# A change to a kernel

A Trainium2 kernel in raw Bass. Each change is traced through the code before it is run; then its result is given, and at the end why.

## The inputs

From the reference program:

~~~python
D_MODEL = 1024
BATCH = 1
SEQ = 512
DEPTH = 2
GRID_W = 64
CTX_LEN = 256
N_MIXERS = 4
KIND_POOL = 0
KIND_CONV = 1
KIND_MLA = 2
KIND_DIFF = 3
ATTN_KINDS = (KIND_MLA, KIND_DIFF)
Q_BLOCK = 128
ROPE_BASE = 10000.0
NORM_EPS = 1e-6
D_FF = 4 * D_MODEL
POOL_WINDOWS = (2, 4, 8, 16)
POOL_GROUP = D_MODEL // len(POOL_WINDOWS)
CONV_WIDTH = 3
MLA_HEADS = D_MODEL // 128
MLA_NOPE = 128
MLA_ROPE = 64
MLA_V = 128
MLA_Q_LORA = 3 * D_MODEL // 8
MLA_KV_LORA = D_MODEL // 4
MLA_SCALE = (MLA_NOPE + MLA_ROPE) ** -0.5
DIFF_HEADS = D_MODEL // 128
DIFF_HEAD_DIM = D_MODEL // (2 * DIFF_HEADS)
DIFF_SCALE = DIFF_HEAD_DIM ** -0.5
kernel_name = "hybrid_interleaved_diffusion_trunk"
_drawn_inputs = setup_inputs
def setup_inputs(seed: int = 0) -> dict:
    key = jax.random.key(seed)
    k = jax.random.split(key, 24)
    def nrm(i, shape, scale):
        return jax.random.normal(k[i], shape, jnp.float32) * scale
    n_pool = len(range(KIND_POOL, DEPTH, N_MIXERS))
    n_conv = len(range(KIND_CONV, DEPTH, N_MIXERS))
    n_mla = len(range(KIND_MLA, DEPTH, N_MIXERS))
    n_diff = len(range(KIND_DIFF, DEPTH, N_MIXERS))
    D = D_MODEL
    return dict(
        x=nrm(0, (BATCH, SEQ, D), 1.0),
        c=nrm(1, (BATCH, D), 1.0),
        ctx=nrm(2, (BATCH, CTX_LEN, D), 1.0),
        c_ctx=nrm(3, (D,), 1.0),
        ada_w=nrm(4, (DEPTH, D, 6 * D), 0.5 * D ** -0.5),
        ada_b=nrm(5, (DEPTH, 6 * D), 0.02),
        norm_g=1.0 + nrm(6, (DEPTH, 4, D), 0.05),
        ffn_w1=nrm(7, (DEPTH, D, D_FF), D ** -0.5),
        ffn_w2=nrm(8, (DEPTH, D_FF, D), D_FF ** -0.5),
        pool_w=nrm(9, (n_pool, len(POOL_WINDOWS), POOL_GROUP, POOL_GROUP), POOL_GROUP ** -0.5),
        pool_scale=1.0 + nrm(10, (n_pool, D), 0.1),
        conv_in_w=nrm(11, (n_conv, D, 3 * D), D ** -0.5),
        conv_w=nrm(12, (n_conv, CONV_WIDTH, D), CONV_WIDTH ** -0.5),
        conv_out_w=nrm(13, (n_conv, D, D), D ** -0.5),
        mla_w_down=nrm(14, (n_mla, D, MLA_Q_LORA + MLA_KV_LORA + MLA_ROPE), D ** -0.5),
        mla_g_q=1.0 + nrm(15, (n_mla, MLA_Q_LORA), 0.05),
        mla_g_kv=1.0 + nrm(16, (n_mla, MLA_KV_LORA), 0.05),
        mla_w_uq=nrm(17, (n_mla, MLA_Q_LORA, MLA_HEADS * (MLA_NOPE + MLA_ROPE)), MLA_Q_LORA ** -0.5),
        mla_w_ukv=nrm(18, (n_mla, MLA_KV_LORA, MLA_HEADS * (MLA_NOPE + MLA_V)), MLA_KV_LORA ** -0.5),
        mla_w_o=nrm(19, (n_mla, MLA_HEADS * MLA_V, D), (MLA_HEADS * MLA_V) ** -0.5),
        diff_w_qkv=nrm(20, (n_diff, D, 3 * D), D ** -0.5),
        diff_lambda=nrm(21, (n_diff, 4, DIFF_HEAD_DIM), 0.1),
        diff_g_subln=1.0 + nrm(22, (n_diff, 2 * DIFF_HEAD_DIM), 0.05),
        diff_w_o=nrm(23, (n_diff, D, D), D ** -0.5),
    )
def setup_inputs(seed=0):
    import zlib
    import numpy as np
    out = dict(_drawn_inputs(seed))
    spreads = {}
    factors = {}
    for name, (base, spread) in spreads.items():
        noise = np.random.default_rng([zlib.crc32(name.encode()), seed]).standard_normal(out[name].shape)
        drawn = base * np.exp(spread * noise) if base else spread * noise
        out[name] = __import__('jax').numpy.asarray(drawn.astype(out[name].dtype))
    for name, factor in factors.items():
        out[name] = (out[name] * factor).astype(out[name].dtype)
    return out
~~~

## The kernel

This version passes the check below. Parts that the changes do not touch are left out, as marked.

~~~python
from contextlib import ExitStack
import concourse.bass as bass
from concourse import mybir
F32 = mybir.dt.float32
F32R = mybir.dt.float32r
ALU = mybir.AluOpType
ACT = mybir.ActivationFunctionType
P = 128
D = 1024
NC = D // P
T = 512
NT = T // P
FF = 4096
EPS = 1e-6
WINDOWS = (2, 4, 8, 16)
GROUP = D // len(WINDOWS)
UK, UN = 4, 512
BANKS = UN // P
QUARTERS = 4
QF = FF // QUARTERS
Q_UNITS = 8
POOL_U = 0
FFN_U = (1, 1 + 4 * Q_UNITS + 16)
CONV_U = 1 + 4 * Q_UNITS
OUT_U = CONV_U + 12
UNITS = FFN_U[1] + 4 * Q_UNITS
RAW_SLOTS = 2
CV_GROUPS = (0, 1, 3, 4)
CV_COLS = (0, 256, 128, 384)
SHIFT_M, SCALE_M, GATE_M, SHIFT_F, SCALE_F, GATE_F = range(6)
FIRST_SEGS = (SCALE_M, SHIFT_M, GATE_M, SCALE_F, SHIFT_F)
LATER_SEGS = 7
ADA_SLOTS = 3
ADA_FIRST = len(FIRST_SEGS) * NC
ADA_DVE = 3 * NC
ADA_Q = 2 * LATER_SEGS
LOOP_Q = QUARTERS - 1
LAST_STEPS = (3, 3, 3, 3, 2, 0, 0, 0)
ADA_ORDER = (*range(2 * NC), *range(ADA_DVE, ADA_DVE + 4), *range(2 * NC, ADA_DVE), *range(ADA_DVE + 4, ADA_FIRST))
Y_SLOTS = 2
ORDER_SLOTS = (0, 1, 2, 5, 6) + tuple(i % 5 if i < 4 * NC else i % 3 for i in range(5, ADA_FIRST))
FIRST_SLOTS = tuple(ORDER_SLOTS[ADA_ORDER.index(a)] for a in range(ADA_FIRST))
V_ADA_B = 0
V_NORM_G = 2 * 6 * NC
V_POOL = V_NORM_G + 2 * 4 * NC
V_CONV = V_POOL + NC
V_C = V_CONV + 3 * NC
V_END = V_C + NC
R_BANK, R2_BANK, Y_BANK, XV_BANK = 6, 5, (0, 7, 7, 7), (1, 4, 4)
ADA_STEPS = (4, 4, 4, 6, 7, 8, 10, 12, 16)
ROW_BANKS = (6, 3)
def trunk(nc, x, c, ada_w, ada_b, norm_g, ffn_w1, ffn_w2, pool_w, pool_scale, conv_in_w, conv_w, conv_out_w, out):
    with ExitStack() as ctx:
        def sb(name, shape, dt=F32):
            return ctx.enter_context(nc.sbuf_tensor(name, shape, dt))
        def sem(name):
            return ctx.enter_context(nc.semaphore(name))
# ... lines 58 to 67 left out
        ada_sum = sb("ada_sum", [P, LATER_SEGS, D])
# ... lines 69 to 73 left out
        silu_t = sb("silu_t", [P, 4, NC])
# ... lines 75 to 79 left out
        ones = sb("ones", [P, P])
# ... lines 81 to 84 left out
        ps = ctx.enter_context(nc.psum_tensor("ps", [P, 8, T], F32))
# ... lines 86 to 89 left out
        diag_x = work[:, 0, 1, :].rearrange("p (j q) -> p j q", j=NT)
        xn_tok = ada_sum[:, 3:7, :]
        h_pool = work[:, :, 2, :]
        x_squares = work[:, :, 2, :]
        bands = sums[:, :, :].rearrange("p a t -> p (a t)").rearrange("p (g t) -> p g t", g=len(WINDOWS))
        ends = [work[:, e, 1, :].rearrange("p (g t) -> p g t", g=len(WINDOWS)) for e in range(2)]
        ada_row = ada_sum[0:1, 3:5, :]
        def ada_slot(a):
            s = FIRST_SLOTS[a]
            if s >= 5:
                return y[:, 2 * s - 6:2 * s - 4, :].rearrange("p a t -> p (a t)")
            return ada_raw[:, s, :] if s < ADA_SLOTS else raw[:, 1, (s - ADA_SLOTS) * D:(s - ADA_SLOTS + 1) * D]
        def ada_value(a):
            return 16 * ORDER_SLOTS[:ADA_ORDER.index(a) + 1].count(FIRST_SLOTS[a])
        flat = ada_sum[:, :, :].rearrange("p s d -> p (s d)")
# ... lines 105 to 109 left out
        ada_in = [sem(f"ada_in{s}") for s in range(max(FIRST_SLOTS) + 1)]
        consts_ready, ident_zero, eps_ready = sem("consts_ready"), sem("ident_zero"), sem("eps_ready")
        vec_turned, vec_ready = sem("vec_turned"), sem("vec_ready")
        exp_ready, silu_step = sem("exp_ready"), sem("silu_step")
        x_turned, x_copied = sem("x_turned"), sem("x_copied")
        w_hi_ready, w_lo_ready, w_lo_by_pool = sem("w_hi_ready"), sem("w_lo_ready"), sem("w_lo_by_pool")
        unit_done, bank_done = sem("unit_done"), sem("bank_done")
        ada_used, ada_cols, mod_step, mod_ready, sums_zero = sem("ada_used"), sem("ada_cols"), sem("mod_step"), sem("mod_ready"), sem("sums_zero")
        bands_step, bands_ready = sem("bands_step"), sem("bands_ready")
        xn_ready, xn_turned, windowed, window_copied = sem("xn_ready"), sem("xn_turned"), sem("windowed"), sem("window_copied")
        ada_rows, row_copied = sem("ada_rows"), sem("row_copied")
        mean_scale = sem("mean_scale")
        pool_mean, pool_h, pool_diff = sem("pool_mean"), sem("pool_h"), sem("pool_diff")
        relu_done, hid_hi, hid_sq, hid_lo = sem("relu_done"), sem("hid_hi"), sem("hid_sq"), sem("hid_lo")
        y_zero, y_sum, pool_gate_ready = sem("y_zero"), sem("y_sum"), sem("pool_gate_ready")
        y_sq, v_ready, v_sq = sem("y_sq"), sem("v_ready"), sem("v_sq")
        yy_added, xv_ready, xv_added, x_sq = sem("yy_added"), sem("xv_ready"), sem("xv_added"), sem("x_sq")
        yy_cols, xv_cols, xx_step, xx_ready = sem("yy_cols"), sem("xv_cols"), sem("xx_step"), sem("xx_ready")
        rms_ready, rcp_ready, diag_ready, bcast_done = sem("rms_ready"), sem("rcp_ready"), sem("diag_ready"), sem("bcast_done")
# ... lines 129 to 136 left out
        def pair(u):
            return (u - 1) // 2
        def unit_wait(eng, first, pairs):
            if first:
                eng.wait_ge(unit_done, pairs + 1)
            else:
                eng.wait_ge(bank_done, NC + BANKS * (pairs + 1))
        def raw_value(u):
            n = 0
            for v in range(u % 2, u + 1, 2):
                n += 32 if CONV_U <= v < OUT_U and (v - CONV_U) // 2 in CV_GROUPS else 16
            return n
        def col(base, chunk):
            return vec[:, base + chunk:base + chunk + 1]
        GATES = ((0, 2), (0, 5), (1, 2), (1, 5))
        INPUTS = ((0, 3), (1, 0), (1, 3))
        VECTORS = ((0, 0, SCALE_M, 0), (1, 0, SHIFT_M, 1),
                   (2, 0, GATE_M, 5),
                   (None, 0, SCALE_F, 2), (None, 0, SHIFT_F, 7),
                   (0, 0, GATE_F, 0),
                   (1, 1, SHIFT_M, 1), (2, 1, SCALE_M, 2), (3, 1, GATE_M, 3),
                   (4, 1, SHIFT_F, 1), (5, 1, SCALE_F, 2), (6, 1, GATE_F, 3))
        AT_BOUNDARY = ((3, 4, None), (6, 7, 8), (9, 10, 11))
        GATE_MADE = (3, 6, 9, 12)
        INPUT_MADE = (5, 8, 11)
        SECOND = (None, CONV_U + 1, FFN_U[1] + 1)
        def add_wait(eng, sem_x, value):
            if isinstance(value, int) and value <= 0:
                return
            eng.wait_ge(sem_x, value)
        def split_wait(eng, u, q=0):
            eng.wait_ge(w_lo_ready, q * Q_UNITS + (u + 1))
        def ada_landed(i, last):
            n = [FIRST_SLOTS.count(s) for s in range(ADA_SLOTS)]
            if last:
                return 16 * (n[i % 3] + (LOOP_Q * LATER_SEGS if i % 3 < 2 else 0) + i // 3 + 1)
            return 16 * (n[i % 2] + i // 2 + 1)
        def last_units(j):
            at = sum(LAST_STEPS[:j])
            return range(at, at + LAST_STEPS[j])
        def raw_cols(slot, cols=slice(0, UN)):
            return raw[:, slot, :].rearrange("p (k n) -> p k n", k=UK)[:, :, cols]
        def w_rows(w):
            return w.rearrange("(k p) n -> p k n", p=P)
        @block.sync
        def _(sp):
            sp.dma_start(vec_rows[0:V_NORM_G, 0, :], ada_b.rearrange("l (r p) -> (l r) p", p=P)).then_inc(vec_in, 16)
            at = 0
            for v, n in ((norm_g.rearrange("l g (r p) -> (l g r) p", p=P), V_POOL - V_NORM_G),
                         (pool_scale.rearrange("l (r p) -> (l r) p", p=P), NC),
                         (conv_w.rearrange("l w (r p) -> (l w r) p", p=P), 3 * NC),
                         (c.rearrange("l (r p) -> (l r) p", p=P), NC)):
                sp.dma_start(vec_rows[at:at + n, 1, :], v).then_inc(vec_in, 16)
                at += n
            for j in range(NT):
                sp.dma_start(x_tok[:, j, :], x[0, j * P:(j + 1) * P, :]).then_inc(x_in[j], 16)
            def load_ada(i):
                a = ADA_ORDER[i]
                if ORDER_SLOTS[i] in ORDER_SLOTS[:i]:
                    before = ADA_ORDER[max(b for b in range(i) if ORDER_SLOTS[b] == ORDER_SLOTS[i])]
                    if before >= ADA_DVE:
                        sp.wait_ge(ada_rows, before - ADA_DVE + 1)
                    else:
                        sp.wait_ge(ada_used, before + 1)
                seg, k = FIRST_SEGS[a // NC], a % NC
                sp.dma_start(ada_slot(a), ada_w[0, k * P:(k + 1) * P, seg * D:(seg + 1) * D]).then_inc(ada_in[FIRST_SLOTS[a]], 16)
            def load_mlp(layer, q, j):
                u = FFN_U[layer] + j
                if u > 1 or not isinstance(q, int):
                    sp.wait_ge(w_lo_ready, q * Q_UNITS + (u - 1))
                if j < 4:
                    src = ffn_w1[layer, (j % 2) * UK * P:(j % 2 + 1) * UK * P,
                                 bass.ds(q * QF + (j // 2) * UN, UN)]
                else:
                    src = ffn_w2[layer, bass.ds(q * QF + (j % 2) * UK * P, UK * P),
                                 (j // 2 - 2) * UN:(j // 2 - 1) * UN]
                sp.dma_start(raw_cols(u % 2), w_rows(src)).then_inc(raw_in[u % 2], 16)
            for a in range(ADA_SLOTS + Y_SLOTS):
                load_ada(a)
            sp.wait_ge(x_turned, NC)
            sp.wait_ge(x_sq, NT)
            sp.wait_ge(xn_ready, NT)
            for a in range(ADA_SLOTS + Y_SLOTS, 2 * NC):
                load_ada(a)
            sp.dma_start(raw[:, 0, :].rearrange("p (g n) -> p g n", g=2 * len(WINDOWS)),
                         pool_w[0].rearrange("g (k p) n -> p (g k) n", p=P)).then_inc(raw_in[0], 16)
            for a in range(2 * NC, 4 * NC + 2):
                load_ada(a)
            sp.wait_ge(ada_rows, max(a for a in ADA_ORDER[:4 * NC] if FIRST_SLOTS[a] >= ADA_SLOTS) - ADA_DVE + 1)
            load_mlp(0, 0, 0)
            for a in range(4 * NC + 2, ADA_FIRST):
                load_ada(a)
            with sp.Fori(0, LOOP_Q) as q:
                for j in range(1, Q_UNITS):
                    load_mlp(0, q, j)
                load_mlp(0, q + 1, 0)
            for j in range(1, Q_UNITS):
                load_mlp(0, LOOP_Q, j)
            for u in range(CONV_U, FFN_U[1]):
                split_wait(sp, u - 2)
                if u < OUT_U:
                    g, kk = (u - CONV_U) // 2, (u - CONV_U) % 2
# ... lines 239 to 244 left out
                    else:
                        n = (g // 3) * UN
                        sp.dma_start(raw_cols(u % 2), w_rows(rows[:, n:n + UN])).then_inc(raw_in[u % 2], 16)
                else:
                    g, kk = (u - OUT_U) // 2, (u - OUT_U) % 2
# ... lines 250 to 254 left out
            for half in range(2):
                for j in range(NT):
                    sp.wait_ge(out_made, half * NT + j + 1)
                    sp.dma_start(out[0, j * P:(j + 1) * P, half * T:(half + 1) * T],
                                 x_tok[:, j, half * T:(half + 1) * T]).then_inc(out_done, 16)
            sp.wait_ge(out_done, 16 * 2 * NT)
        @block.tensor
        def _(pe):
            def multiply(u, q, hi, lo, chunks, need, rows_first=False, cols=None):
                first = (u - 1) % 2 == 0
                banks = [BANKS * (pair(u) % 2) + m for m in range(BANKS)]
                cols = cols or [m * P for m in range(BANKS)]
                split_wait(pe, u, q)
                def products(kk, m):
                    n = kk * UN + cols[m]
                    a, b = w_hi[:, u % 2, n:n + P], w_lo[:, u % 2, n:n + P]
                    o = ps[:, banks[m], :]
                    nc.tensor.matmul(o, a, hi[:, chunks[kk], :], start=first and kk == 0, stop=False)
                    nc.tensor.matmul(o, a, lo[:, chunks[kk], :], start=False, stop=False)
                    return nc.tensor.matmul(o, b, hi[:, chunks[kk], :], start=False, stop=not first and kk == UK - 1)
# ... lines 275 to 289 left out
            def mlp_unit(layer, q, j):
                u = FFN_U[layer] + j
                half = UK * (j % 2)
                chunks = [half + kk for kk in range(UK)]
                if j < 4:
                    multiply(u, q, in_hi, in_lo, chunks,
                             lambda kk, n=NC * (1 + 2 * layer) + half: pe.wait_ge(h_lo, n + kk + 1), rows_first=j == 1)
                else:
                    multiply(u, q, mid_hi, mid_lo, chunks,
                             lambda kk, n=layer * QUARTERS * NC + half: pe.wait_ge(hid_lo, q * NC + (n + kk + 1)))
            def stat_cols(bank, at, src):
                for j in range(NT):
                    mm = nc.tensor.matmul(ps[:, bank, at + j:at + j + 1], src[:, j * P:(j + 1) * P], ones[:, 0:1],
                                          start=True, stop=True)
                return mm
            def broadcast(k):
                pe.wait_ge(diag_ready, k)
                nc.tensor.matmul(ps[:, R_BANK if k % 2 else R2_BANK, :], ones[:, :], diag_y if k % 2 else diag_x,
                                 start=True, stop=True).then_inc(bcast_done, 1)
            def reduce_vector(i):
                s, _, _, bank = VECTORS[i]
                if s is None:
                    pe.wait_ge(row_copied, 2 * (i - 3) + 2)
                    for m in range(NC):
                        mm = nc.tensor.matmul(ps[:, bank, m:m + 1], ada_row[:, i - 3, m * P:(m + 1) * P], ones[0:1, 0:1],
                                              start=True, stop=True)
                    mm.then_inc(ada_cols, 1)
                    return
                pe.wait_ge(ada_used, NC * (i + 1) if i < 3 else ADA_DVE + QUARTERS * ADA_Q)
                for m in range(NC):
                    mm = nc.tensor.matmul(ps[:, bank, m:m + 1], ada_sum[:, s, m * P:(m + 1) * P], ones[:, 0:1],
                                          start=True, stop=True)
                mm.then_inc(ada_cols, 1)
            def ada_unit(a):
                i, k = a // NC - 3, a % NC
                pe.wait_ge(ada_in[FIRST_SLOTS[a]], ada_value(a))
                for half in range(2):
                    mm = nc.tensor.matmul(ps[0:1, ROW_BANKS[i] + half, :], silu_t[:, 3, k:k + 1],
                                          ada_slot(a)[:, half * T:(half + 1) * T], start=k == 0, stop=k == NC - 1)
                mm.then_inc(ada_rows, 1)
            def keep_warm(bank, count):
                for _ in range(count):
                    nc.tensor.matmul(ps[:, bank, 0:P], ones[:, :], ident[:, :], start=True, stop=True)
            def boundary(b):
                if b in (1, 2):
                    if b == 1:
                        pe.wait_ge(y_sum, NC * (QUARTERS - 1) + 4)
                    else:
                        pe.wait_ge(v_ready, NC * b + 4)
                    for i in AT_BOUNDARY[b]:
                        reduce_vector(i)
                    pe.wait_ge(mod_ready, 6 * b - 3 * (b - 1))
                    keep_warm(0, 0)
                pe.wait_ge(v_ready, NC * (b + 1))
                pe.wait_ge(yy_added, (NC - 1) * (b + 1))
                stat_cols(Y_BANK[b], 0, sums[:, 0, :]).then_inc(yy_cols, 1)
                pe.wait_ge(xv_added, (NC - 1) * (b + 1))
                stat_cols(XV_BANK[b], 0, sums[:, 1, :])
                stat_cols(XV_BANK[b], NT, sums[:, 2, :]).then_inc(xv_cols, 1)
                broadcast(2 * b + 1)
                if b == 0:
                    reduce_vector(4)
                else:
                    keep_warm(0, 8)
                broadcast(2 * b + 2)
                keep_warm(0 if b else 3, 8 if b else 8)
            def turn_block(bank, src, half, j):
                for i in range(NC // 2):
                    tr = nc.tensor.transpose(ps[:, bank, i * P:(i + 1) * P], src[:, half * NC // 2 + i, j * P:(j + 1) * P], ident[:, :])
                return tr
            def result():
                pe.wait_ge(y_sum, NC * (2 * QUARTERS - 1) + 4)
                for j in range(NT):
                    turn_block(j, xs, 0, j).then_inc(x_back, 1)
# ... lines 364 to 366 left out
                for half in range(2):
                    for j in range(NT):
# ... lines 369 to 372 left out
                        elif j == Y_BANK[3] - NT:
                            pe.wait_ge(rms_ready, 8)
                        turn_block(NT + j, y, half, j).then_inc(out_turned, 1)
            pe.wait_ge(consts_ready, 2)
            pe.wait_ge(vec_in, 16 * 5)
# ... lines 378 to 390 left out
            for n in range(NC):
# ... lines 392 to 394 left out
                for j in range(NT):
# ... lines 396 to 401 left out
                    for i, (src, table) in enumerate(parts):
                        mm = nc.tensor.matmul(ps[:, 6 + n % 2, j * P:(j + 1) * P], xn_tok[:, src, n * P:(n + 1) * P], table,
                                              start=i == 0, stop=i == len(parts) - 1)
                mm.then_inc(windowed, 1)
                if n == 5:
                    pe.wait_ge(x_copied, NC)
                    reduce_vector(0)
            def turn_xn(n):
                if n >= 2:
                    pe.wait_ge(pool_h, n - 1)
                for j in range(NT):
                    tr = nc.tensor.transpose(ps[:, 3 + n % 2, j * P:(j + 1) * P], xn_tok[:, j, n * P:(n + 1) * P], ident[:, :])
                tr.then_inc(xn_turned, 1)
            turn_xn(0)
            turn_xn(1)
            reduce_vector(1)
            pe.wait_ge(window_copied, NC)
            ada_unit(ADA_DVE)
            turn_xn(2)
            ada_unit(ADA_DVE + 1)
            turn_xn(3)
            ada_unit(ADA_DVE + 2)
            ada_unit(ADA_DVE + 3)
            pe.wait_ge(w_lo_ready, 1)
            for n in range(NC):
                if n < 2:
                    turn_xn(2 * n + 4)
                    turn_xn(2 * n + 5)
                if n == 3:
# ... lines 431 to 434 left out
                for kk in range(2):
                    pe.wait_ge(h_lo, 2 * g + kk + 1)
                    at = (2 * g + kk) * GROUP + (n % 2) * P
                    a, b = w_hi[:, 0, at:at + P], w_lo[:, 0, at:at + P]
                    nc.tensor.matmul(bank, a, in_hi[:, 2 * g + kk, :], start=kk == 0, stop=False)
                    nc.tensor.matmul(bank, a, in_lo[:, 2 * g + kk, :], start=False, stop=False)
                    mm = nc.tensor.matmul(bank, b, in_hi[:, 2 * g + kk, :], start=False, stop=kk == 1)
                mm.then_inc(bank_done, 1)
                for a in range(ADA_STEPS[n], ADA_STEPS[n + 1]):
                    ada_unit(ADA_DVE + a)
                if n == NC - 1:
                    reduce_vector(3)
            boundary(0)
            with pe.Fori(0, LOOP_Q) as q:
                for j in range(Q_UNITS):
                    mlp_unit(0, q, j)
            for j in range(Q_UNITS):
                if j == 6:
# ... lines 453 to 471 left out
        def _(act):
            def split_hi(u, q=0):
                raw_at = raw_value(u + Q_UNITS * q) if isinstance(q, int) else q * (16 * Q_UNITS // 2) + raw_value(u)
                act.wait_ge(raw_in[u % 2], raw_at)
                if u == 2:
                    act.wait_ge(bank_done, NC)
                elif u > 2:
                    unit_wait(act, (u - 3) % 2 == 0, q * (Q_UNITS // 2) + pair(u - 2))
                nc.scalar.activation(w_hi[:, u % 2, :], raw[:, u % 2, :], ACT.Copy).then_inc(w_hi_ready, 1)
            def finish(b, n, src):
                layer, g = GATES[b]
                if n >= 3:
                    act.wait_ge(xv_added if b < 3 else yy_added, (NC - 1) * b + n - 2)
                to = sums if n == 0 else work[:, n % 2]
                if b == 0:
                    nc.scalar.activation(to[:, 0, :], src, ACT.Square, scale=col(V_POOL, n)).then_inc(y_sq, 1)
                    act.wait_ge(pool_gate_ready, 1)
                    gate = pool_gate[:, n:n + 1]
                else:
                    nc.scalar.activation(to[:, 0, :], src, ACT.Square).then_inc(y_sq, 1)
                    act.wait_ge(y_sq, NC * b + n + 1)
                    act.wait_ge(mod_ready, GATE_MADE[b])
                    gate = mod[:, layer, g, n:n + 1]
                nc.scalar.activation(y[:, n, :], src, ACT.Copy, scale=gate).then_inc(v_ready, 1)
                if b < 3:
                    act.wait_ge(v_ready, NC * b + n + 1)
                    nc.scalar.activation(to[:, 2, :], y[:, n, :], ACT.Square).then_inc(v_sq, 1)
            def root(k):
                if k % 2:
                    act.wait_ge(yy_cols, k // 2 + 1)
                    to, src = rms_y, ps[:, Y_BANK[k // 2], 0:NT]
                else:
                    if k == 0:
                        act.wait_ge(x_sq, NT)
                    else:
                        act.wait_ge(xx_ready, k // 2)
                    to, src = rms_x, xx[:, :]
                nc.scalar.activation(to[:, 0, :], src, ACT.Sqrt, bias=eps[:, 0:1], scale=1.0 / D).then_inc(rms_ready, 1)
            def load_ada(q, units, slots):
                for i in units:
                    act.wait_ge(ada_used, q * ADA_Q + ADA_DVE + (i + 1 - slots if i >= slots else 0))
                    seg, kk = i % LATER_SEGS, i // LATER_SEGS
                    rows = bass.ds(q * 2 * P + kk * P, P)
                    src = (ada_w[0, rows, GATE_F * D:(GATE_F + 1) * D] if seg == 0 else
                           ada_w[1, rows, (seg - 1) * D:seg * D])
                    act.dma_start(ada_raw[:, i % slots, :], src).then_inc(ada_in[i % slots], 16)
            def hidden(layer, q, j):
                for m in range(BANKS):
                    n = BANKS * (j // 2) + m
                    i = layer * QUARTERS * NC + n
                    act.wait_ge(bank_done, q * (BANKS * Q_UNITS // 2) + (NC + BANKS * pair(FFN_U[layer] + j) + m + 1))
                    if i >= 2:
                        act.wait_ge(hid_lo, q * NC + (i - 1))
                    nc.scalar.activation(relu[:, n % 2, :], ps[:, BANKS * (j // 2) + m, :], ACT.Relu).then_inc(relu_done, 1)
                    act.wait_ge(relu_done, q * NC + (i + 1))
                    nc.scalar.activation(mid_hi[:, n, :], relu[:, n % 2, :], ACT.Square).then_inc(hid_hi, 1)
            def mlp_quarter(layer, q, last=False):
                b = 1 + 2 * layer
                for j in range(Q_UNITS):
                    u = FFN_U[layer] + j
                    if last and layer == 0 and j == 0:
                        load_ada(q, (2,), 3)
                    if j == 3:
                        hidden(layer, q, j)
                    if last and j == 7:
                        for n in range(4, NC):
                            act.wait_ge(y_sum, NC * (QUARTERS * (layer + 1) - 1) + n + 1)
                            finish(b, n, y[:, n, :])
                    elif not (last and u + Q_UNITS * q + 2 >= UNITS):
                        split_hi(u + 2, q)
                    if j == 1:
                        hidden(layer, q, j)
                    if last and j == 5:
                        for n in range(4):
                            act.wait_ge(y_sum, NC * (QUARTERS * (layer + 1) - 1) + n + 1)
                            finish(b, n, y[:, n, :])
                    if layer == 0:
                        if last and j < Q_UNITS - 1:
                            load_ada(q, last_units(j + 1), 3)
                        elif not last and j + 1 < LATER_SEGS:
                            load_ada(q, (2 * j + 2, 2 * j + 3), 2)
                        elif not last and j + 1 == Q_UNITS:
                            load_ada(q + 1, (0, 1), 2)
            def boundary(b):
                root(2 * b + 1)
                if b == 0:
                    copy_row(1)
                else:
                    split_hi(SECOND[b])
                root(2 * b + 2)
                layer, a = INPUTS[b]
                act.wait_ge(mod_ready, INPUT_MADE[b])
                for n in range(NC):
                    act.wait_ge(h_norm, NC * b + n + 1)
                    nc.scalar.activation(y[:, n, :], y[:, n, :], ACT.Identity, bias=mod[:, layer, a + 1, n:n + 1],
                                         scale=mod[:, layer, a, n:n + 1]).then_inc(h_full, 1)
                    act.wait_ge(h_full, NC * b + n + 1)
                    nc.scalar.activation(in_hi[:, n, :], y[:, n, :], ACT.Copy).then_inc(h_hi, 1)
                    if b == 0 and n == 1:
                        split_hi(2)
            def copy_row(i):
                act.wait_ge(ada_rows, NC * (i + 1))
                for half in range(2):
                    nc.scalar.activation(ada_row[:, i, half * T:(half + 1) * T], ps[0:1, ROW_BANKS[i] + half, :],
                                         ACT.Copy).then_inc(row_copied, 1)
            act.wait_ge(vec_turned, 1)
            nc.scalar.activation(vec[:, :], ps[:, 5, 0:V_END], ACT.Copy).then_inc(vec_ready, 1)
            act.wait_ge(vec_ready, 1)
            nc.scalar.activation(silu_t[:, 0, :], vec[:, V_C:V_END], ACT.Exp, scale=-1.0).then_inc(exp_ready, 1)
            act.wait_ge(eps_ready, 1)
            for j in range(NT):
# ... lines 583 to 590 left out
            for n in range(NC):
                act.wait_ge(windowed, n + 1)
                if n == NC - 2 * Y_SLOTS:
                    act.wait_ge(ada_used, ADA_SLOTS + Y_SLOTS)
                nc.scalar.activation(y[:, n, :], ps[:, 6 + n % 2, :], ACT.Copy).then_inc(window_copied, 1)
            split_hi(POOL_U)
# ... lines 597 to 609 left out
                    n = i - 1
                    act.wait_ge(pool_diff, i)
                    nc.scalar.activation(in_hi[:, n, :], y[:, n, :], ACT.Copy).then_inc(h_hi, 1)
            for i in range(NC):
                act.wait_ge(bank_done, i + 1)
                finish(0, i, ps[:, i % 3, :])
                if i == 5:
                    copy_row(0)
                    split_hi(1)
            boundary(0)
            act.wait_ge(ada_rows, 2 * NC)
            load_ada(0, (0, 1), 2)
            with act.Fori(0, LOOP_Q) as q:
                mlp_quarter(0, q)
            mlp_quarter(0, LOOP_Q, last=True)
            boundary(1)
            for g in range(6):
# ... lines 627 to 656 left out
            for half in range(2):
                for j in range(NT):
                    act.wait_ge(x_back, half * NT + j + 1)
                    nc.scalar.activation(x_tok[:, j, half * T:(half + 1) * T], ps[:, j, :], ACT.Copy).then_inc(x_back_copied, 1)
                if half == 0:
                    root(7)
        @block.vector
        def _(dve):
            def split_lo(u, q=0):
                dve.wait_ge(w_hi_ready, q * Q_UNITS + (u + 1))
                nc.vector.tensor_tensor(w_lo[:, u % 2, :], raw[:, u % 2, :], w_hi[:, u % 2, :].bitcast(F32), ALU.subtract).then_inc(w_lo_ready, 1)
            def first_ada(a):
                s, k = a // NC, a % NC
                dve.wait_ge(ada_in[FIRST_SLOTS[a]], ada_value(a))
                if k:
                    dve.wait_ge(ada_used, a)
                    nc.vector.scalar_tensor_tensor(out=ada_sum[:, s, :], in0=ada_slot(a), scalar=silu_t[:, 3, k:k + 1],
                                                   in1=ada_sum[:, s, :], op0=ALU.mult, op1=ALU.add).then_inc(ada_used, 1)
                else:
                    nc.vector.tensor_scalar(ada_sum[:, s, :], ada_slot(a), silu_t[:, 3, 0:1], None, ALU.mult).then_inc(ada_used, 1)
            def later_ada(q, units, last):
                dve.wait_ge(sums_zero, 1)
                for i in units:
                    slots = 3 if last else 2
                    dve.wait_ge(ada_in[i % slots], (0 if last else q * (16 * LATER_SEGS)) + ada_landed(i, last))
                    dve.wait_ge(ada_used, q * ADA_Q + (ADA_DVE + i - LATER_SEGS + 1))
                    k, s = q * 2 + i // LATER_SEGS, i % LATER_SEGS
                    nc.vector.scalar_tensor_tensor(out=ada_sum[:, s, :], in0=ada_raw[:, i % slots, :], scalar=silu_t[:, 3, bass.ds(k, 1)],
                                                   in1=ada_sum[:, s, :], op0=ALU.mult, op1=ALU.add).then_inc(ada_used, 1)
# ... lines 686 to 703 left out
            def reciprocal_rms(k):
                rms, diag = (rms_y, diag_y) if k % 2 else (rms_x, diag_x)
                dve.wait_ge(rms_ready, k + 1)
                nc.vector.reciprocal(rms[:, 1, :], rms[:, 0, :]).then_inc(rcp_ready, 1)
                dve.wait_ge(rcp_ready, k + 1)
                if k in (0, 7):
                    return
                for j in range(NT):
                    op = nc.vector.tensor_scalar(diag[:, j, :], ident[:, :], rms[:, 1, j:j + 1], None, ALU.mult)
                op.then_inc(diag_ready, 1)
            def add_squares(n, ready, value, before):
                dve.wait_ge(ready, value)
                add_wait(dve, yy_added, before)
                nc.vector.tensor_tensor(sums[:, 0, :], sums[:, 0, :], work[:, n % 2, 0, :], ALU.add).then_inc(yy_added, 1)
            def finish(b, n):
                if n >= 1:
                    add_squares(n, y_sq, NC * b + n + 1, (NC - 1) * b + n - 1)
                if b == 3:
                    return
                to = sums if n == 0 else work[:, n % 2]
                dve.wait_ge(v_ready, NC * b + n + 1)
                nc.vector.tensor_tensor(to[:, 1, :], xs[:, n, :], y[:, n, :], ALU.mult).then_inc(xv_ready, 1)
                if n >= 1:
                    dve.wait_ge(v_sq, NC * b + n + 1)
                    dve.wait_ge(xv_ready, NC * b + n + 1)
                    add_wait(dve, xv_added, (NC - 1) * b + n - 1)
                    nc.vector.tensor_tensor(sums[:, 1:3, :], sums[:, 1:3, :], work[:, n % 2, 1:3, :], ALU.add).then_inc(xv_added, 1)
# ... lines 731 to 743 left out
            def boundary(b):
                first, second, third = AT_BOUNDARY[b]
                if b > 0:
                    make_mod(first)
                    make_mod(second)
                    make_mod(third)
                reciprocal_rms(2 * b + 1)
                new_xx(b)
                reciprocal_rms(2 * b + 2)
                if b == 0:
                    make_mod(first)
                dve.wait_ge(bcast_done, 2 * b + 1)
                def normed(n):
                    nc.vector.tensor_tensor(y[:, n, :], y[:, n, :], ps[:, R_BANK, :], ALU.mult).then_inc(y_norm, 1)
                def low(n):
                    dve.wait_ge(h_hi, NC * (b + 1) + n + 1)
                    nc.vector.tensor_tensor(in_lo[:, n, :], y[:, n, :], in_hi[:, n, :].bitcast(F32), ALU.subtract).then_inc(h_lo, 1)
                normed(0)
                for n in range(NC):
                    dve.wait_ge(y_norm, NC * b + n + 1)
                    nc.vector.tensor_tensor(xs[:, n, :], xs[:, n, :], y[:, n, :], ALU.add).then_inc(x_new, 1)
                    if n + 1 < NC:
                        normed(n + 1)
                    if n == 0:
                        dve.wait_ge(bcast_done, 2 * b + 2)
                    dve.wait_ge(x_new, NC * b + n + 1)
                    nc.vector.tensor_tensor(y[:, n, :], xs[:, n, :], ps[:, R2_BANK, :], ALU.mult).then_inc(h_norm, 1)
                    if b == 0 and n == 0:
                        make_mod(second)
                    if n > 0:
                        low(n - 1)
                    if n in ((0, 6) if b == 0 else (4,)):
                        dve.wait_ge(w_lo_by_pool, b + 1 + (b > 0 or n == 6))
                        nc.vector.tensor_copy(note[:, 1:2], note[:, 0:1]).then_inc(w_lo_ready, 1)
                low(NC - 1)
            def result():
                reciprocal_rms(7)
                for half in range(2):
                    for j in range(NT):
                        dve.wait_ge(out_turned, half * NT + j + 1)
                        dve.wait_ge(x_back_copied, half * NT + j + 1)
                        rows = x_tok[:, j, half * T:(half + 1) * T]
                        nc.vector.scalar_tensor_tensor(out=rows, in0=ps[:, NT + j, :], scalar=rms_y[:, 1, j:j + 1], in1=rows, op0=ALU.mult, op1=ALU.add).then_inc(out_made, 1)
            def hidden(layer, q, j):
                for m in range(BANKS):
                    n = BANKS * (j // 2) + m
                    i = layer * QUARTERS * NC + n
                    dve.wait_ge(hid_hi, q * NC + (i + 1))
                    nc.vector.tensor_tensor(relu[:, n % 2, :], relu[:, n % 2, :], relu[:, n % 2, :], ALU.mult).then_inc(hid_sq, 1)
                    dve.wait_ge(hid_sq, q * NC + (i + 1))
                    nc.vector.tensor_tensor(mid_lo[:, n, :], relu[:, n % 2, :], mid_hi[:, n, :].bitcast(F32), ALU.subtract).then_inc(hid_lo, 1)
            def mlp_quarter(layer, q, last=False):
                b = 1 + 2 * layer
                for j in range(Q_UNITS):
                    u = FFN_U[layer] + j
                    if j == 3:
                        hidden(layer, q, j)
                    if j in (5, 7):
                        dve.wait_ge(y_zero, layer + 1)
                        for m in range(BANKS):
                            n = BANKS * (j // 2 - 2) + m
                            dve.wait_ge(bank_done, q * (BANKS * Q_UNITS // 2) + (NC + BANKS * pair(u) + m + 1))
                            nc.vector.tensor_tensor(y[:, n, :], y[:, n, :], ps[:, BANKS * (j // 2 - 2) + m, :], ALU.add).then_inc(y_sum, 1)
                            if last and n > 4:
                                finish(b, n - 1)
                    if last and j == 7:
                        finish(b, NC - 1)
                    elif not (last and u + Q_UNITS * q + 2 >= UNITS):
                        split_lo(u + 2, q)
                    if j == 1:
                        hidden(layer, q, j)
                    if last and j == 5:
                        if layer == 0:
                            make_mod(5)
                        for n in range(4):
                            finish(b, n)
                    if layer == 0:
                        if last and LAST_STEPS[j]:
                            later_ada(q, last_units(j), True)
                        elif not last and j < LATER_SEGS:
                            later_ada(q, (2 * j, 2 * j + 1), False)
# ... lines 825 to 904 left out
        def _(pool):
            nc.gpsimd.memset(ident[:, :], 0.0).then_inc(ident_zero, 1)
            nc.gpsimd.memset(ones[:, :], 1.0).then_inc(consts_ready, 1)
            pool.wait_ge(ident_zero, 1)
            nc.gpsimd.affine_select(out=ident[:, :], in_=ident[:, :], compare_op=ALU.not_equal, fill=1.0, base=0,
                                    pattern=[[-1, P]], channel_multiplier=1).then_inc(consts_ready, 1)
            nc.gpsimd.memset(eps[:, :], EPS).then_inc(eps_ready, 1)
            steps = [0]
            def step(op):
                steps[0] += 1
                op.then_inc(bands_step, 1)
                pool.wait_ge(bands_step, steps[0])
            def split_lo(u):
                pool.wait_ge(w_hi_ready, u + 1)
                nc.gpsimd.tensor_tensor(w_lo[:, u % 2, :], raw[:, u % 2, :], w_hi[:, u % 2, :].bitcast(F32), ALU.subtract).then_inc(w_lo_by_pool, 1)
            step(nc.gpsimd.memset(sums[:, :, :], 1.0))
            for g, w in enumerate(WINDOWS):
# ... lines 922 to 930 left out
            step(op)
            for g, w in enumerate(WINDOWS):
                half = w // 2
                for e, t, n in [(0, t, t + half) for t in range(half)] + [(1, P - half + 1 + r, w - 1 - r) for r in range(half - 1)]:
                    op = nc.gpsimd.tensor_scalar(ends[e][:, g, t:t + 1], bands[:, g, P + t:P + t + 1], w / n, None, ALU.mult)
            op.then_inc(bands_ready, 1)
            split_lo(1)
            split_lo(2)
            pool.wait_ge(ada_cols, len(FIRST_SEGS))
            nc.gpsimd.memset(ada_sum[:, :, :], 0.0).then_inc(sums_zero, 1)
            pool.wait_ge(h_lo, 2 * NC)
            nc.gpsimd.memset(y[:, :, :], 0.0).then_inc(y_zero, 1)
            pool.wait_ge(ada_cols, 8)
            nc.gpsimd.memset(cu[:, :, 0:1], 0.0)
            nc.gpsimd.memset(cu[:, :, T + 1:T + 2], 0.0).then_inc(cu_pad, 1)
            split_lo(SECOND[1])
            split_lo(SECOND[2])
            pool.wait_ge(h_lo, 4 * NC)
            nc.gpsimd.memset(y[:, :, :], 0.0).then_inc(y_zero, 1)
_INS = ['x', 'c', 'ada_w', 'ada_b', 'norm_g', 'ffn_w1', 'ffn_w2', 'pool_w', 'pool_scale', 'conv_in_w', 'conv_w', 'conv_out_w']
def kernel(**inputs):
# ... lines 952 to 957 left out
    for name in _INS:
        a = _np.ascontiguousarray(inputs[name])
        arrays[f"in_{name}_dram"] = a
        args.append(nc.dram_tensor(f"in_{name}_dram", a.shape, _mybir.dt.from_np(a.dtype), kind="ExternalInput").ap())
    args.append(nc.dram_tensor("out_dram", (1, T, D), _mybir.dt.float32, kind="ExternalOutput").ap())
# ... lines 963 to 966 left out
~~~

## The check

Each version is built for the chip and then run in the instruction-level simulator with its race detector on. The run must end, and the outputs must be finite and agree with the reference within bounds. A version can fail by a data race, a semaphore race, a deadlock, NaN or inf, wrong values, a read of memory that it has not written, or a refusal by the build. The simulator fills memory that was never written with NaN and refuses most reads of bytes that still belong to an earlier tile.

## Change 1, to the kernel above

~~~diff
--- before.py
+++ after.py
@@ -33,12 +33,15 @@
 ADA_SLOTS = 3
 ADA_FIRST = len(FIRST_SEGS) * NC
 ADA_DVE = 3 * NC
+ADA_POOL = 4 * NC
 ADA_Q = 2 * LATER_SEGS
 LOOP_Q = QUARTERS - 1
 LAST_STEPS = (3, 3, 3, 3, 2, 0, 0, 0)
-ADA_ORDER = (*range(2 * NC), *range(ADA_DVE, ADA_DVE + 4), *range(2 * NC, ADA_DVE), *range(ADA_DVE + 4, ADA_FIRST))
+ADA_ORDER = (*range(2 * NC), 24, 25, 16, 17, 26, 18, 19, 27, 20, 21, 28, 22, 23, 29, 32, 33, 30, 34, 35, 31, *range(36, ADA_FIRST))
 Y_SLOTS = 2
-ORDER_SLOTS = (0, 1, 2, 5, 6) + tuple(i % 5 if i < 4 * NC else i % 3 for i in range(5, ADA_FIRST))
+_OTHERS = [a for a in ADA_ORDER[2 * NC:] if not ADA_DVE <= a < ADA_POOL]
+ORDER_SLOTS = (0, 1, 2, 5, 6) + tuple(i % 5 for i in range(5, 2 * NC)) + tuple(
+    3 + a % 2 if ADA_DVE <= a < ADA_POOL else (_OTHERS.index(a) + 1) % 3 for a in ADA_ORDER[2 * NC:])
 FIRST_SLOTS = tuple(ORDER_SLOTS[ADA_ORDER.index(a)] for a in range(ADA_FIRST))
 V_ADA_B = 0
 V_NORM_G = 2 * 6 * NC
@@ -47,8 +50,8 @@
 V_C = V_CONV + 3 * NC
 V_END = V_C + NC
 R_BANK, R2_BANK, Y_BANK, XV_BANK = 6, 5, (0, 7, 7, 7), (1, 4, 4)
-ADA_STEPS = (4, 4, 4, 6, 7, 8, 10, 12, 16)
-ROW_BANKS = (6, 3)
+ADA_STEPS = (0, 0, 0, 0, 2, 4, 5, 6, 8)
+ROW_BANK = 6
 def trunk(nc, x, c, ada_w, ada_b, norm_g, ffn_w1, ffn_w2, pool_w, pool_scale, conv_in_w, conv_w, conv_out_w, out):
     with ExitStack() as ctx:
         def sb(name, shape, dt=F32):
@@ -93,7 +96,7 @@
         x_squares = work[:, :, 2, :]
         bands = sums[:, :, :].rearrange("p a t -> p (a t)").rearrange("p (g t) -> p g t", g=len(WINDOWS))
         ends = [work[:, e, 1, :].rearrange("p (g t) -> p g t", g=len(WINDOWS)) for e in range(2)]
-        ada_row = ada_sum[0:1, 3:5, :]
+        ada_row = ada_sum[0:1, 3, :]
         def ada_slot(a):
             s = FIRST_SLOTS[a]
             if s >= 5:
@@ -117,6 +120,7 @@
         ada_used, ada_cols, mod_step, mod_ready, sums_zero = sem("ada_used"), sem("ada_cols"), sem("mod_step"), sem("mod_ready"), sem("sums_zero")
         bands_step, bands_ready = sem("bands_step"), sem("bands_ready")
         xn_ready, xn_turned, windowed, window_copied = sem("xn_ready"), sem("xn_turned"), sem("windowed"), sem("window_copied")
+        ada_scaled, ada_by_pool = sem("ada_scaled"), sem("ada_by_pool")
         ada_rows, row_copied = sem("ada_rows"), sem("row_copied")
         mean_scale = sem("mean_scale")
         pool_mean, pool_h, pool_diff = sem("pool_mean"), sem("pool_h"), sem("pool_diff")
@@ -152,7 +156,7 @@
         INPUTS = ((0, 3), (1, 0), (1, 3))
         VECTORS = ((0, 0, SCALE_M, 0), (1, 0, SHIFT_M, 1),
                    (2, 0, GATE_M, 5),
-                   (None, 0, SCALE_F, 2), (None, 0, SHIFT_F, 7),
+                   (1, 0, SCALE_F, 3), (None, 0, SHIFT_F, 7),
                    (0, 0, GATE_F, 0),
                    (1, 1, SHIFT_M, 1), (2, 1, SCALE_M, 2), (3, 1, GATE_M, 3),
                    (4, 1, SHIFT_F, 1), (5, 1, SCALE_F, 2), (6, 1, GATE_F, 3))
@@ -194,8 +198,10 @@
                 a = ADA_ORDER[i]
                 if ORDER_SLOTS[i] in ORDER_SLOTS[:i]:
                     before = ADA_ORDER[max(b for b in range(i) if ORDER_SLOTS[b] == ORDER_SLOTS[i])]
-                    if before >= ADA_DVE:
-                        sp.wait_ge(ada_rows, before - ADA_DVE + 1)
+                    if before >= ADA_POOL:
+                        sp.wait_ge(ada_rows, before - ADA_POOL + 1)
+                    elif before >= ADA_DVE:
+                        sp.wait_ge(ada_by_pool, before - ADA_DVE + 1)
                     else:
                         sp.wait_ge(ada_used, before + 1)
                 seg, k = FIRST_SEGS[a // NC], a % NC
@@ -220,12 +226,10 @@
                 load_ada(a)
             sp.dma_start(raw[:, 0, :].rearrange("p (g n) -> p g n", g=2 * len(WINDOWS)),
                          pool_w[0].rearrange("g (k p) n -> p (g k) n", p=P)).then_inc(raw_in[0], 16)
-            for a in range(2 * NC, 4 * NC + 2):
+            for a in range(2 * NC, ADA_FIRST):
                 load_ada(a)
-            sp.wait_ge(ada_rows, max(a for a in ADA_ORDER[:4 * NC] if FIRST_SLOTS[a] >= ADA_SLOTS) - ADA_DVE + 1)
+            sp.wait_ge(ada_by_pool, NC)
             load_mlp(0, 0, 0)
-            for a in range(4 * NC + 2, ADA_FIRST):
-                load_ada(a)
             with sp.Fori(0, LOOP_Q) as q:
                 for j in range(1, Q_UNITS):
                     load_mlp(0, q, j)
@@ -309,22 +313,25 @@
             def reduce_vector(i):
                 s, _, _, bank = VECTORS[i]
                 if s is None:
-                    pe.wait_ge(row_copied, 2 * (i - 3) + 2)
+                    pe.wait_ge(row_copied, 2)
                     for m in range(NC):
-                        mm = nc.tensor.matmul(ps[:, bank, m:m + 1], ada_row[:, i - 3, m * P:(m + 1) * P], ones[0:1, 0:1],
+                        mm = nc.tensor.matmul(ps[:, bank, m:m + 1], ada_row[:, m * P:(m + 1) * P], ones[0:1, 0:1],
                                               start=True, stop=True)
                     mm.then_inc(ada_cols, 1)
                     return
-                pe.wait_ge(ada_used, NC * (i + 1) if i < 3 else ADA_DVE + QUARTERS * ADA_Q)
+                if i == 3:
+                    pe.wait_ge(ada_by_pool, NC)
+                else:
+                    pe.wait_ge(ada_used, NC * (i + 1) if i < 3 else ADA_DVE + QUARTERS * ADA_Q)
                 for m in range(NC):
                     mm = nc.tensor.matmul(ps[:, bank, m:m + 1], ada_sum[:, s, m * P:(m + 1) * P], ones[:, 0:1],
                                           start=True, stop=True)
                 mm.then_inc(ada_cols, 1)
             def ada_unit(a):
-                i, k = a // NC - 3, a % NC
+                k = a % NC
                 pe.wait_ge(ada_in[FIRST_SLOTS[a]], ada_value(a))
                 for half in range(2):
-                    mm = nc.tensor.matmul(ps[0:1, ROW_BANKS[i] + half, :], silu_t[:, 3, k:k + 1],
+                    mm = nc.tensor.matmul(ps[0:1, ROW_BANK + half, :], silu_t[:, 3, k:k + 1],
                                           ada_slot(a)[:, half * T:(half + 1) * T], start=k == 0, stop=k == NC - 1)
                 mm.then_inc(ada_rows, 1)
             def keep_warm(bank, count):
@@ -346,6 +353,8 @@
                 pe.wait_ge(xv_added, (NC - 1) * (b + 1))
                 stat_cols(XV_BANK[b], 0, sums[:, 1, :])
                 stat_cols(XV_BANK[b], NT, sums[:, 2, :]).then_inc(xv_cols, 1)
+                if b == 0:
+                    reduce_vector(3)
                 broadcast(2 * b + 1)
                 if b == 0:
                     reduce_vector(4)
@@ -416,12 +425,8 @@
             turn_xn(1)
             reduce_vector(1)
             pe.wait_ge(window_copied, NC)
-            ada_unit(ADA_DVE)
             turn_xn(2)
-            ada_unit(ADA_DVE + 1)
             turn_xn(3)
-            ada_unit(ADA_DVE + 2)
-            ada_unit(ADA_DVE + 3)
             pe.wait_ge(w_lo_ready, 1)
             for n in range(NC):
                 if n < 2:
@@ -441,9 +446,7 @@
                     mm = nc.tensor.matmul(bank, b, in_hi[:, 2 * g + kk, :], start=False, stop=kk == 1)
                 mm.then_inc(bank_done, 1)
                 for a in range(ADA_STEPS[n], ADA_STEPS[n + 1]):
-                    ada_unit(ADA_DVE + a)
-                if n == NC - 1:
-                    reduce_vector(3)
+                    ada_unit(ADA_POOL + a)
             boundary(0)
             with pe.Fori(0, LOOP_Q) as q:
                 for j in range(Q_UNITS):
@@ -555,7 +558,7 @@
             def boundary(b):
                 root(2 * b + 1)
                 if b == 0:
-                    copy_row(1)
+                    copy_row()
                 else:
                     split_hi(SECOND[b])
                 root(2 * b + 2)
@@ -569,10 +572,10 @@
                     nc.scalar.activation(in_hi[:, n, :], y[:, n, :], ACT.Copy).then_inc(h_hi, 1)
                     if b == 0 and n == 1:
                         split_hi(2)
-            def copy_row(i):
-                act.wait_ge(ada_rows, NC * (i + 1))
+            def copy_row():
+                act.wait_ge(ada_rows, NC)
                 for half in range(2):
-                    nc.scalar.activation(ada_row[:, i, half * T:(half + 1) * T], ps[0:1, ROW_BANKS[i] + half, :],
+                    nc.scalar.activation(ada_row[:, half * T:(half + 1) * T], ps[0:1, ROW_BANK + half, :],
                                          ACT.Copy).then_inc(row_copied, 1)
             act.wait_ge(vec_turned, 1)
             nc.scalar.activation(vec[:, :], ps[:, 5, 0:V_END], ACT.Copy).then_inc(vec_ready, 1)
@@ -613,11 +616,10 @@
             for i in range(NC):
                 act.wait_ge(bank_done, i + 1)
                 finish(0, i, ps[:, i % 3, :])
-                if i == 5:
-                    copy_row(0)
+                if i == 6:
                     split_hi(1)
             boundary(0)
-            act.wait_ge(ada_rows, 2 * NC)
+            act.wait_ge(ada_rows, NC)
             load_ada(0, (0, 1), 2)
             with act.Fori(0, LOOP_Q) as q:
                 mlp_quarter(0, q)
@@ -934,6 +936,18 @@
                 for e, t, n in [(0, t, t + half) for t in range(half)] + [(1, P - half + 1 + r, w - 1 - r) for r in range(half - 1)]:
                     op = nc.gpsimd.tensor_scalar(ends[e][:, g, t:t + 1], bands[:, g, P + t:P + t + 1], w / n, None, ALU.mult)
             op.then_inc(bands_ready, 1)
+            pool.wait_ge(silu_step, 3)
+            pool.wait_ge(ada_cols, 2)
+            for a in range(ADA_DVE, ADA_POOL):
+                k = a % NC
+                pool.wait_ge(ada_in[FIRST_SLOTS[a]], ada_value(a))
+                if k == 0:
+                    nc.gpsimd.tensor_scalar(ada_sum[:, 1, :], ada_slot(a), silu_t[:, 3, 0:1], None, ALU.mult).then_inc(ada_by_pool, 1)
+                    continue
+                nc.gpsimd.tensor_scalar(ada_slot(a), ada_slot(a), silu_t[:, 3, k:k + 1], None, ALU.mult).then_inc(ada_scaled, 1)
+                pool.wait_ge(ada_scaled, k)
+                pool.wait_ge(ada_by_pool, k)
+                nc.gpsimd.tensor_tensor(ada_sum[:, 1, :], ada_sum[:, 1, :], ada_slot(a), ALU.add).then_inc(ada_by_pool, 1)
             split_lo(1)
             split_lo(2)
             pool.wait_ge(ada_cols, len(FIRST_SEGS))
~~~

### Trace

1. Hunks in order.
- Constants: `ADA_POOL = 32`; new `ADA_ORDER`, `ORDER_SLOTS`, `FIRST_SLOTS`.
- `ADA_STEPS` now covers 8 units; `ROW_BANKS` (6, 3) becomes `ROW_BANK = 6`, so PSUM banks 6 and 7.
- `ada_row` shrinks to `ada_sum[0:1, 3, :]`.
- New semaphores `ada_scaled`, `ada_by_pool`.
- `VECTORS[3]`: from a row at bank 2 to `ada_sum[:, 1]` at bank 3.
- SP: slot-reuse waits, and one loop of loads before `load_mlp(0, 0, 0)`.
- PE: `reduce_vector`, `ada_unit`; `reduce_vector(3)` moves into `boundary(0)`; four early `ada_unit` calls go.
- ACT: one `copy_row()`, left only in `boundary(0)`; `split_hi(1)` moves to `i == 6`.
- GpSimd: a new multiply-add loop for units 24 to 31 into `ada_sum[:, 1, :]`.

2. Slots. The order holds 16 + 20 + 4 = 40 distinct units. The first 16 use slots 0,1,2,5,6,0,1,2,3,4,0,1,2,3,4,0. Units 24..31 alternate 3,4. The others run 16→1, 17→2, 18→0, ..., 23→2, 32→0, 33→1, 34→2, 35→0, 36→1, 37→2, 38→0, 39→1. Unit 24 has three earlier or equal uses of slot 3 (units 8, 13, 24), so `ada_value` is 48. Counts for slots 0..2 are 9, 9, 8, and `ada_landed` takes them from `FIRST_SLOTS`, so the later loads stay consistent.

3. Can the SP loads deadlock? Unit 24 waits `ada_used >= 14`. Unit 26 waits `ada_by_pool >= 1`, and GpSimd needs `ada_cols >= 2`, that is `reduce_vector(1)`, which needs `ada_used >= 16`; units 0..15 are already issued. Unit 35 waits `ada_rows >= 1`, given by PE after pool bank n = 3 (`ADA_STEPS[3:5]` = 0, 2). Units 38 and 39 wait for 4 and 5, given after n = 4 and n = 5. The MLP load then waits `ada_by_pool >= 8`; unit 31 is issued before 36. ACT blocks in `split_hi(1)` only after `finish(0, 6)`, while `ada_rows` 5 comes from PE at n = 5. No cycle is visible in the printed lines. The order of the `first_ada` calls on DVE is left out.

4. Does `load_mlp(0, 0, 0)` overwrite `raw[:, 1, :]` (slots 3 and 4) too early? The last GpSimd add reads slot 4 and only then raises `ada_by_pool` to 8; each add waits for the previous one. `sp.wait_ge(ada_by_pool, NC)` closes it.

5. The GpSimd loop. For k = 1 the scale is in place, then `ada_scaled >= 1`, `ada_by_pool >= 1`, then the add; for k = 7 the waits are 7 and 7. All operands are SBUF, so the engine's lack of PSUM access does not matter. The Trainium skill's GPSIMD page says consecutive Pool instructions do not form a barrier between cores; here the waits are present. `ada_sum[:, 1]` was last read by `reduce_vector(1)`, covered by `ada_cols >= 2`. `silu_step >= 3` rests on left-out increments.

6. Is `ada_row` safe against `xn_tok`, which shares `ada_sum[:, 3]`? `copy_row` waits `ada_rows >= 8`; the last `ada_unit` follows every `turn_xn` on PE, and matmuls complete in program order. Closed. The memset waits `ada_cols >= 5`, after both `reduce_vector(3)` and `reduce_vector(4)`.

7. Banks 6 and 7 as row banks. First writes come after `pe.wait_ge(window_copied, NC)`, so the window copies out of 6 and 7 are done. Who reads them, and who writes next? ACT's `boundary(0)` runs `root(1)`, then `copy_row()`, whose first half reads `ps[0:1, 6, :]`. PE's `boundary(0)` runs the `stat_cols`, `reduce_vector(3)`, then `broadcast(1)`, which writes `ps[:, R_BANK, :]` with `R_BANK` = 6.

8. Is that read ordered before that write? `reduce_vector(3)` now waits only `ada_by_pool >= 8`. `broadcast(1)` waits `diag_ready >= 1`. DVE gives that in `reciprocal_rms(1)` after `rms_ready >= 2`, which is `root(1)`'s increment. `root(1)` stands before `copy_row()` on ACT, so its completion says nothing about the copy. The only wait on `row_copied` is in `reduce_vector(4)`, after `broadcast(1)`. In the old code `copy_row(0)` emptied bank 6 and `reduce_vector(3)` waited `row_copied >= 2` before `boundary(0)`; that wait has gone. So an ACT read and a PE write of bank 6, partition 0, same bytes, have no order. The Trainium skill's PSUM page states that TensorE writing and ScalarE reading one bank and quadrant together is a collision. If PE is early, the copied row is also wrong.

9. Bank 7: `reduce_vector(4)` waits `row_copied >= 2` before writing it, so the second half is covered.

10. Bank 3 for vector 3. `reduce_vector(3)` writes columns 0..7. After `broadcast(2)` PE runs `keep_warm(3, 8)`, writing `ps[:, 3, 0:P]`. `broadcast(2)` waits `diag_ready >= 2`, raised in `reciprocal_rms(2)`; DVE calls `make_mod(first)`, that is `make_mod(3)`, only after that. The body of `make_mod` is left out, but the table's bank number is where vector 3 is put for it. No printed wait between `broadcast(2)` and `keep_warm(3, 8)` covers a read of bank 3, so this is a second unordered pair if `make_mod` reads the table's bank; `keep_warm` would leave ones there. The old bank for vector 3 was 2.

11. Weighing. Slot reuse, the GpSimd chain and the MLP load close. Bank 6 fails on fully printed lines: `copy_row()` and `broadcast(1)` have no common wait on any schedule, though the copy will often finish first. Bank 3 is a likely second fault, which could also give wrong values. The forecast is a report of an unordered PSUM access in `boundary(0)`, ahead of any comparison of outputs.

Verdict before the run: it fails with a data race (chance of passing: 4 in 100).

### Result

The version failed with a data race.

~~~text
PsumBankConflict: PSUM bank conflict (core 0): PE WRITE(ps) and the earlier Activation READ(ps) both use PSUM bank 6, partitions 0-31, and nothing orders them: the earlier instruction is Activation instruction #75 and engine PE is only synchronized with Activation instructions through #74.
Prior Instruction I-3224 : ACT Activation wait:S[ada_rows]>=8 out=[dt.float32@ada_sum_set+3072:[[7168, 1], [1, 512]]] in=[dt.float32@ps_set+3072:[[4096, 1], [1, 512]], 0, 1, 0] func=ActivationFunctionType.Copy  update:S[row_copied]++1
Current Instruction I-683 :  PE Matmult wait:S[diag_ready]>=1 out=[dt.float32@ps_set+3072:[[4096, 128], [1, 512]]] in=[dt.float32@work_set:[[3072, 128], [1, 512]], dt.float32@ones_set:[[128, 128], [1, 128]]] start_tensor_calc=True stop_tensor_calc=True tile_size=(128, 128) tile_position=(0, 0)  update:S[bcast_done]++1
~~~

## Trying a fix

Step 8 found it: Activation #75, reading bank 6 on `ada_rows` >= 8, is the first half of `copy_row()`; the PE write is `broadcast(1)`. PE must await `row_copied` before broadcasting. Step 10's likely bank 3 conflict is mended too, by returning vector 3 to bank 2.

~~~diff
--- before.py
+++ after.py
@@ -157,5 +157,5 @@
         VECTORS = ((0, 0, SCALE_M, 0), (1, 0, SHIFT_M, 1),
                    (2, 0, GATE_M, 5),
-                   (1, 0, SCALE_F, 3), (None, 0, SHIFT_F, 7),
+                   (1, 0, SCALE_F, 2), (None, 0, SHIFT_F, 7),
                    (0, 0, GATE_F, 0),
                    (1, 1, SHIFT_M, 1), (2, 1, SCALE_M, 2), (3, 1, GATE_M, 3),
@@ -356,4 +356,5 @@
                 if b == 0:
                     reduce_vector(3)
+                    pe.wait_ge(row_copied, 2)
                 broadcast(2 * b + 1)
                 if b == 0:
~~~

`row_copied` >= 2 puts both bank reads before `broadcast(1)`. It cannot form a cycle: `copy_row()` needs `yy_cols` through `root(1)` and eight `ada_rows`, all issued earlier by PE. Bank 2 is free once `v_ready` reaches 8, since `finish(0, 5)` read it last, and `keep_warm(3, 8)` misses it. The remaining risk lies in left-out lines, such as the meaning of `silu_step` >= 3 and the waits in `make_mod`. Chance of passing: 85 in 100.

The patched version passed the check.

The pass confirms that the `row_copied` wait orders the bank 6 pair and makes no deadlock; no chip ran it. It cures the fault. A count of 1 would do for bank 6, since the first half's copy is the one that reads it, and `reduce_vector(4)` waits for 2 anyway; the count of 2 also holds `broadcast(1)` behind the second half's copy, which reads bank 7 and needs no such order. The bank 2 hunk takes back one table entry, rests on the left-out `make_mod` and was not tested alone.

## Why change 1 failed

The deciding rule comes from the message and the Trainium skill's PSUM page: two engines that touch one bank and quadrant need an order between them. In the passing kernel `copy_row(0)` emptied bank 6, and `reduce_vector(3)` waited for `row_copied` >= 2 before `boundary(0)`.

A chip can be harmed (not run): if the two overlap, that page gives `PSUM_COLLISION` and wrong read data, and an early matmul would overwrite the row.

The trace in hindsight. Steps 7 and 8 decided it, and both hold: same bank, same two instructions, no order between them. The slot counts 9, 9, 8, the value 48 and the waits for `ada_rows` 4 and 5 recount correctly.

Step 10's second pair, `keep_warm(3, 8)` over vector 3's columns in bank 3, rested on the left-out `make_mod`, and no run tests it. The patched version removes that possible overlap by putting the vector in bank 2.

Step 3's `first_ada` order and step 5's `silu_step` increments also rested on left-out lines. The patched version leaves both areas as they were, and its pass bears out, in the simulator only, that the new slot order and the GpSimd loop finish and agree.

To carry over. When a change moves work to another engine and drops a wait with it, list every PSUM bank which that wait also protected. Check that the next access by another engine to the same bank and quadrant is ordered after the reader has completed. The increment of an earlier instruction on the reader's queue is not enough.
